# A change to a kernel

A Trainium2 kernel in raw Bass for eight cores. Each change is traced through the code before it is run; then its result is given, and at the end why.

## The inputs

From the reference program:

~~~python
D_MODEL = 1024
BATCH = 1
SEQ = 512
DEPTH = 1
N_META = 16
CHUNK = 64
PAD = CHUNK - N_META
M_HEADS = 4
R_HEADS = 4
HEAD_DIM = D_MODEL // (M_HEADS + R_HEADS)
M_WIDTH = M_HEADS * HEAD_DIM
R_WIDTH = R_HEADS * HEAD_DIM
MIX_WIDTH = M_WIDTH + R_WIDTH
PROJ_WIDTH = 4 * M_WIDTH + 4 * R_WIDTH + 2 * M_HEADS
PEER_HEADS = 8
PEER_KEYS = 128
PEER_EXPERTS = PEER_KEYS * PEER_KEYS
PEER_TOPK = 16
PEER_QDIM = 256
PEER_TOKEN_BLOCK = 256
ROPE_BASE = 10000.0
EPS = 1e-6
kernel_name = "hymba_mlstm_retnet_peer_block"
F32 = jnp.float32
_drawn_inputs = setup_inputs
def setup_inputs(seed: int = 0) -> dict:
    key = jax.random.key(seed)
    ks = jax.random.split(key, 16)
    nrm = jax.random.normal
    x = nrm(ks[0], (BATCH, SEQ, D_MODEL), F32)
    meta_tokens = nrm(ks[1], (N_META, D_MODEL), F32)
    norm1_w = 1.0 + 0.01 * nrm(ks[2], (DEPTH, D_MODEL), F32)
    w_in = nrm(ks[3], (DEPTH, D_MODEL, PROJ_WIDTH), F32) * D_MODEL ** -0.5
    i_bias = 0.1 * nrm(ks[4], (DEPTH, M_HEADS), F32)
    f_bias = jnp.linspace(3.0, 6.0, M_HEADS, dtype=F32)[None, :] + 0.01 * nrm(ks[5], (DEPTH, M_HEADS), F32)
    gate_bias = jnp.concatenate([i_bias, f_bias], axis=-1)
    m_norm_w = 1.0 + 0.01 * nrm(ks[6], (DEPTH, M_WIDTH), F32)
    r_norm_w = 1.0 + 0.01 * nrm(ks[7], (DEPTH, R_WIDTH), F32)
    w_out = nrm(ks[8], (DEPTH, MIX_WIDTH, D_MODEL), F32) * MIX_WIDTH ** -0.5
    norm2_w = 1.0 + 0.01 * nrm(ks[9], (DEPTH, D_MODEL), F32)
    peer_w_query = nrm(ks[10], (DEPTH, D_MODEL, PEER_HEADS * PEER_QDIM), F32) * D_MODEL ** -0.5
    peer_sub_keys = nrm(ks[11], (DEPTH, 2, PEER_KEYS, PEER_QDIM // 2), F32) * (PEER_QDIM // 2) ** -0.5
    peer_w_down = nrm(ks[12], (DEPTH, PEER_EXPERTS, D_MODEL), F32) * D_MODEL ** -0.5
    peer_w_up = nrm(ks[13], (DEPTH, PEER_EXPERTS, D_MODEL), F32) * PEER_HEADS ** -0.5
    final_norm_w = 1.0 + 0.01 * nrm(ks[14], (D_MODEL,), F32)
    return {"x": x, "meta_tokens": meta_tokens, "norm1_w": norm1_w, "w_in": w_in,
            "gate_bias": gate_bias, "m_norm_w": m_norm_w, "r_norm_w": r_norm_w, "w_out": w_out,
            "norm2_w": norm2_w, "peer_w_query": peer_w_query, "peer_sub_keys": peer_sub_keys,
            "peer_w_down": peer_w_down, "peer_w_up": peer_w_up, "final_norm_w": final_norm_w}
def setup_inputs(seed=0):
    import zlib
    import numpy as np
    out = dict(_drawn_inputs(seed))
    spreads = {}
    factors = {'m_norm_w': 23.843, 'r_norm_w': 41.726, 'norm2_w': 21.29, 'final_norm_w': 33.123}
    for name, (base, spread) in spreads.items():
        noise = np.random.default_rng([zlib.crc32(name.encode()), seed]).standard_normal(out[name].shape)
        drawn = base * np.exp(spread * noise) if base else spread * noise
        out[name] = __import__('jax').numpy.asarray(drawn.astype(out[name].dtype))
    for name, factor in factors.items():
        out[name] = (out[name] * factor).astype(out[name].dtype)
    return out
~~~

## The kernel

This version passes the check below. Parts that the changes do not touch are left out, as marked.

~~~python
import math
from contextlib import ExitStack
import concourse.bass as bass
from concourse import mybir
F32 = mybir.dt.float32
F32R = mybir.dt.float32r
F16 = mybir.dt.float16
BF16 = mybir.dt.bfloat16
U32 = mybir.dt.uint32
ALU = mybir.AluOpType
ACT = mybir.ActivationFunctionType
AX = mybir.AxisListType
CORES = 8
P = 128
D = 1024
KD = D // P
SEQ = 512
META = 16
PAD = 16
TOK = PAD + META + SEQ
NQ = SEQ // CORES
MH, RH = 4, 4
NH = MH + RH
HQ = MH * NQ
# ... lines 25 to 31 left out
SMALL = 32
ROWS = [SMALL, P, P, P, P]
KT = len(ROWS)
# ... lines 35 to 38 left out
FIRST_ROWS, SECOND_ROWS, THIRD_ROWS = (slice(n * SMALL, (n + 1) * SMALL) for n in range(3))
STACK = slice(0, 3 * SMALL)
BIG = slice(1, KT)
KHALF = TOK // 2
S_BANK = [4, 6]
U_BANK = [6, 2]
OWN_AT = 288
# ... lines 46 to 53 stand in the diff
G_FIRST = TOK // 2
RING = 8
B_Q = 0
B_KM = B_Q + KD + 1
B_KR_LAST = B_KM + MH
B_KR = [B_KM - 1] + list(range(B_KR_LAST, B_KR_LAST + RH - 1))
B_O = B_KR_LAST + RH - 1
B_V = B_O + KD
B_WO = B_V + NH
B_PQ = B_WO + NH
# ... lines 64 to 68 left out
C_END = C_PAST + NQ
GRING = 9
DRING = 4
# ... lines 72 to 91 stand in the diff
                      keys_in, consts_in, gate_consts, rope_in, ret_in, w_experts, out):
    ctx = ExitStack()
    with ctx:
        def sb(name, shape, dt=F32, scope=ctx):
            return scope.enter_context(nc.sbuf_tensor(name, shape, dt))
        def sem(name):
            return ctx.enter_context(nc.semaphore(name))
# ... lines 99 to 107 left out
        ident = sb("ident", [P, P])
# ... lines 109 to 111 left out
        own_rstd = sb("own_rstd", [P, 2])
# ... lines 113 to 119 left out
        wk_h, wk_l, gain2, h_res, h_gained, fgain, hg = share_place(
            "wk_place", [("wk_h", [P, 2, D], F32R), ("wk_l", [P, 2, D], F32R)],
            [(n, [P, D // 2], F32) for n in ("gain2", "h_res", "h_gained", "fgain")] + [("hg", [P, D], F32)])
        with ExitStack() as mixer_rows:
            xn_h = sb("xn_h", [P, KT, D], F32R, mixer_rows)
            with ExitStack() as region:
                x_cols = sb("x_cols", [P, KD, TOK], scope=region)
# ... lines 127 to 145 stand in the diff
        for i, slot in enumerate(PQ_SLOT):
# ... lines 147 to 153 stand in the diff
            [("gmask", [P, 2, TOPK, NQ], F32), ("diag", [P, DRING, NQ], F32), ("junk2", [P, D // 2], BF16),
             ("query_rows", [P, 2, 2 * P], F32), ("qx", [P, 2, 2 * P], F32), ("sc", [P, 2, 2, NKEY], F32)])
        topv = sb("topv", [P, 2, TOPK])
# ... lines 157 to 173 left out
        rope, xt2, y = share_place("rope_place", [("rope", [P, 2, TOK], F32)], [("xt2", [P, KD // 2, 2, NQ], F32), ("y", [P, NH, NQ], F32)])
        xq = sb("xq", [P, KD, NQ])
        ret = sb("ret", [P, 2, TOK])
        gb = sb("gb", [G_ROWS, 1])
# ... lines 178 to 189 left out
        ps = ctx.enter_context(nc.psum_tensor("ps", [P, 8, 512], F32))
        x_loaded = [sem(f"x_loaded{t}") for t in range(KT)]
# ... lines 192 to 194 left out
        first_loaded, wg_loaded, const_loaded, rope_loaded, ret_loaded, table_loaded = (
            sem(n) for n in ("first_loaded", "wg_loaded", "const_loaded", "rope_loaded", "ret_loaded", "table_loaded"))
# ... lines 197 to 199 left out
        q_rows_ready, q_tr = sem("q_rows_ready"), sem("q_tr")
        wv_loaded = [sem(f"wv_loaded{g}") for g in range(2)]
        w_used, k_hi, k_first, k_lo, k_done, k_turned = (sem(n) for n in ("w_used", "k_hi", "k_first", "k_lo", "k_done", "k_turned"))
        act_step, dve_step = sem("act_step"), sem("dve_step")
        nt_sum, nt_r, nt_rows, nt_hi, nt_lo, xq_ready, own_r_ready, xn_hi, xn_split = (
            sem(n) for n in ("nt_sum", "nt_r", "nt_rows", "nt_hi", "nt_lo", "xq_ready", "own_r_ready", "xn_hi", "xn_split"))
# ... lines 206 to 209 left out
        s_done, p_ready, p_turned, p_hi, p_lo, sr_done, pr_ready, pr_turned, pr_hi, pr_lo = (
            sem(n) for n in ("s_done", "p_ready", "p_turned", "p_hi", "p_lo", "sr_done", "pr_ready", "pr_turned", "pr_hi", "pr_lo"))
# ... lines 212 to 226 left out
        def tile_cols(t):
            return slice(T0[t], T0[t] + ROWS[t])
        def token_rstd(r, t):
            return rstd_rep[0:r, t, 0:1]
        def token_rstd_sq(r, t):
# ... lines 232 to 236 left out
        def pair(j):
            return slice(j * P, (j + 1) * P)
# ... lines 239 to 249 left out
        q_rows = hx[:, :, :].rearrange("p g n -> p (g n)")
        query_part = [ap[:, :, :].rearrange("p g n -> p (g n)") for ap in (hx, tmp, hsq, og)]
        def halves(ap):
# ... lines 253 to 260 stand in the diff
        def _(sp):
            def load_block(b):
                n = ring_use(b)
                if n >= RING:
                    before = RINGED[n - RING]
                    if before == B_KR[0]:
                        sp.wait_ge(k_first, 1)
                    elif before in B_KR:
                        sp.wait_ge(k_lo, B_KR.index(before))
                    else:
                        sp.wait_ge(w_used, blocks_used(before))
                sp.dma_start(raw[:, n % RING, :], w_blocks[b, :, :]).then_inc(w_loaded[n % RING], 16)
            def load_tokens(t):
                sp.dma_start(xf[0:ROWS[t], t, :], x_keys[tile_cols(t), :]).then_inc(x_loaded[t], 16)
            sp.dma_start(gain_col[:, :], gain1_in).then_inc(first_loaded, 16)
            for n in range(KD // 2):
# ... lines 277 to 294 stand in the diff
            for b in range(B_O, B_O + 3):
                load_block(b)
            sp.dma_start(head_gain[:, :, :], head_gain_in).then_inc(table_loaded, 16)
            sp.dma_start(keys_t[:, :, :], keys_in).then_inc(table_loaded, 16)
            for b in range(B_O + 3, B_V):
                load_block(b)
            sp.wait_ge(s_done, 2)
            for h in range(NH):
                sp.dma_start(wv[:, h, :], w_blocks[B_V + h, :, :]).then_inc(wv_loaded[h // MH], 16)
            sp.dma_start(h_res[:, :], x_own_in).then_inc(res_loaded, 16)
            sp.dma_start(gain2[:, :], gain2_in).then_inc(res_loaded, 16)
            sp.dma_start(fgain[:, :], final_gain).then_inc(res_loaded, 16)
            for b in range(B_WO, B_PQ):
                load_block(b)
            def load_queries(i):
                for n in range(4):
                    sp.dma_start(query_place(i)[:, n, :], w_blocks[B_PQ + 4 * i + n, :, :]).then_inc(pq_loaded[i], 16)
            sp.wait_ge(pa_done, KD // 2)
            load_queries(0)
            sp.wait_ge(w_used, blocks_used(B_V + MH - 1))
            load_queries(2)
            sp.wait_ge(pa_done, 2 * (KD // 2))
            load_queries(1)
            sp.wait_ge(w_used, blocks_used(B_WO - 1))
            load_queries(3)
            sp.wait_ge(f_dve, 1)
            sp.dma_start(out[:, 0:512], hg[0:NQ, 0:512]).then_inc(stored, 16)
            sp.wait_ge(stored, 32)
        @block.gpsimd
        def _(pool):
            def split_low(h):
                pool.wait_ge(k_hi, h + 1)
                nc.gpsimd.tensor_tensor(wk_l[:, h % 2, :], raw[:, ring_use(B_KR[h]) % RING, :], wk_h[:, h % 2, :].bitcast(F32),
                                        ALU.subtract).then_inc(k_lo, 1)
            nc.gpsimd.memset(ident[:, :], 1.0).then_inc(ident_ready, 1)
# ... lines 330 to 336 left out
            for n in range(PAIRS * TOPK):
# ... lines 338 to 342 left out
                if 2 * n == PQ_SLOT[1]:
                    pool.wait_ge(w_used, blocks_used(B_PQ + 7))
# ... lines 345 to 350 left out
        def _(act):
            own = [0]
            def link(ins):
                own[0] += 1
                ins.then_inc(act_step, 1)
                act.wait_ge(act_step, own[0])
            nc.scalar.preload_act_table_set("natural_log_exp_and_others")
            def high_cols(k):
# ... lines 359 to 362 left out
                nc.scalar.mul(xt_h[:, k, :], x_cols[:, k, :], gain_col[:, k:k + 1]).then_inc(nt_hi, 1)
            def token_sums(n):
# ... lines 365 to 371 stand in the diff
                act.wait_ge(nt_sum, KT)
                for r, ts in ((P, BIG), (SMALL, slice(0, 1))):
                    last = nc.scalar.activation(sums[0:r, ts], sums[0:r, ts], ACT.Ln, bias=EPS, scale=1.0 / D)
                link(last)
                for r, ts in ((P, BIG), (SMALL, slice(0, 1))):
                    count = ts.stop - ts.start
                    nc.scalar.activation(rstd_sq[0:r, ts], sums[0:r, ts], ACT.Exp, scale=-1.0).then_inc(nt_r, 1)
                    nc.scalar.activation(rstd_rep[0:r, ts, :], sums[0:r, ts].unsqueeze(2).broadcast_to([r, count, MH]), ACT.Exp, scale=-0.5).then_inc(nt_r, 1)
            def high_rows(n):
                t = NORM_OF[n]
                act.wait_ge(x_loaded[t], 16)
                if t == 0:
                    nc.scalar.copy(xn_h[SECOND_ROWS, t, :], xf[FIRST_ROWS, t, :])
                nc.scalar.copy(xn_h[0:ROWS[t], t, :], xf[0:ROWS[t], t, :]).then_inc(xn_hi, 1)
            def split_high(h):
                b = ring_use(B_KR[h])
                act.wait_ge(w_loaded[b % RING], 16 * (b // RING + 1))
                if h >= 2:
                    act.wait_ge(k_done, h - 1)
                nc.scalar.copy(wk_h[:, h % 2, :], raw[:, b % RING, :]).then_inc(k_hi, 1)
# ... lines 392 to 397 left out
                    act.wait_ge(wg_loaded, 16)
                    nc.scalar.copy(wg_split[:, :, 0, :], wg[:, :, :]).then_inc(wg_hi, 1)
# ... lines 400 to 417 stand in the diff
            for t in range(KT):
                bank, at = ROWS_AT[t]
                nc.scalar.copy(rstd_row[:, tile_cols(t)], ps[0:MH, bank, at:at + ROWS[t]])
            for dst, bank in ((slice(0, G_FIRST), 6), (slice(G_FIRST, TOK), 7)):
                for gate, row in ((gf, F_ROW), (gi, 0)):
# ... lines 423 to 436 stand in the diff
                act.wait_ge(qr_done, b + 1)
                nc.scalar.copy(query_part[b], ps[:, QP_BANK + b, :]).then_inc(qr_ready, 1)
            for b in range(4):
                high_qp(b)
            def decay(j):
                act.wait_ge(u_done, j + 1)
                nc.scalar.activation(halves(prob[:, j, :]), both(U_BANK[j]), ACT.Exp, bias=own_col[:, j:j + 1]).then_inc(d_exp, 1)
            act.wait_ge(u_done, 1)
            link(nc.scalar.copy(own_col[:, 0:2], ps[:, U_BANK[0] + 1, OWN_AT:OWN_AT + 2]))
# ... lines 446 to 458 stand in the diff
                for k in range(2 * b, 2 * b + 2):
                    ins = nc.scalar.mul(paT[:, g, k, :], ps[:, PX_BANKS[g][b], (k % 2) * HQ:(k % 2 + 1) * HQ], gain_col[:, k:k + 1])
                ins.then_inc(pa_ready, 1)
            def head_rstd(g):
                act.wait_ge(mean_ready, g + 1)
                for j in range(2):
                    last = nc.scalar.activation(hsq[:, g, pair(j)], hx[:, g, pair(j)], ACT.Square, bias=hstat[:, g, 1, j:j + 1],
                                                accum_out=hstat[:, g, 2, j:j + 1])
                link(last)
                link(nc.scalar.activation(hstat[:, g, 2, :], hstat[:, g, 2, :], ACT.Ln, bias=EPS, scale=1.0 / P))
                nc.scalar.activation(hstat[:, g, 3, :], hstat[:, g, 2, :], ACT.Exp, scale=-0.5).then_inc(hr_ready, 1)
# ... lines 470 to 482 stand in the diff
            head_rstd(0)
            read_weighted(1, 1)
# ... lines 485 to 489 left out
            def read_side(s):
                if s == 0:
                    act.wait_ge(side_done, 1)
                else:
                    act.wait_ge(w_used, blocks_used(B_PQ + 3))
# ... lines 495 to 498 left out
            def read_query(i):
                act.wait_ge(w_used, blocks_used(B_PQ + 4 * i + 3))
# ... lines 501 to 514 left out
            nc.scalar.activation(out_halves(junk2[:, :]), sums_of_both, ACT.Square, accum_out=sums[:, KT:KT + 1]).then_inc(h_squared, 1)
# ... lines 516 to 529 left out
            def expert_diagonal(i, k):
# ... lines 531 to 537 left out
                nc.scalar.mul(diag[:, n % DRING, :], gmask[:, i % 2, k, :], acts[:, i, k:k + 1]).then_inc(diag_ready, 1)
# ... lines 539 to 550 left out
            nc.scalar.activation(junk2[:, :], ps[:, 6, :], ACT.Square, accum_out=sums[:, KT + 2:KT + 3]).then_inc(y_squared, 1)
            act.wait_ge(y_summed, 1)
            link(nc.scalar.activation(sums[:, KT + 3:KT + 4], ps[:, 7, 0:1], ACT.Ln, bias=EPS, scale=1.0 / D))
            nc.scalar.activation(rstd[:, KT + 1:KT + 2], sums[:, KT + 3:KT + 4], ACT.Exp, scale=-0.5).then_inc(f_r, 1)
            act.wait_ge(f_dve, 1)
            nc.scalar.dma_start(out[:, 512:D], hg[NQ:P, 0:512]).then_inc(stored, 16)
        @block.vector
        def _(dve):
# ... lines 559 to 564 left out
            def link(ins):
                step(ins)
                behind()
            def low_cols(k):
                dve.wait_ge(nt_hi, k + 1)
                nc.vector.scalar_tensor_tensor(xt_l[:, k, :], x_cols[:, k, :], gain_col[:, k:k + 1], xt_h[:, k, :].bitcast(F32),
                                               ALU.mult, ALU.subtract).then_inc(nt_lo, 1)
            def low_tokens(n):
                t = NORM_OF[n]
                dve.wait_ge(xn_hi, n + 1)
                low_rows = xn_h[THIRD_ROWS, t, :] if t == 0 else xn_l[:, t, :]
                nc.vector.tensor_tensor(low_rows, xf[0:ROWS[t], t, :], xn_h[0:ROWS[t], t, :].bitcast(F32), ALU.subtract).then_inc(xn_split, 1)
            for k in range(KD):
                low_cols(k)
                if k == 1:
                    dve.wait_ge(wg_hi, 1)
                    nc.vector.tensor_tensor(wg_split[:, :, 1, :], wg[:, :, :], wg_split[:, :, 0, :].bitcast(F32), ALU.subtract).then_inc(wg_lo, 1)
            dve.wait_ge(k_hi, 1)
# ... lines 583 to 590 stand in the diff
                nc.vector.tensor_tensor(two_tiles(qp_l, b), ps[:, QP_BANK + b, :], two_tiles(qp_h, b).bitcast(F32), ALU.subtract).then_inc(qp_lo, 1)
            def turn_keys(h):
                slot = h % 2
                dve.wait_ge(k_done, h + 1)
                if h >= 2:
                    dve.wait_ge(sr_done, 1)
                src = ps[:, 2 * slot:2 * slot + 2, 0:KHALF]
                for a, b in ((high, low), (low, high)):
# ... lines 599 to 609 stand in the diff
            for dst, bank in ((slice(0, G_FIRST), 6), (slice(G_FIRST, TOK), 7)):
                for gate, row in ((gf, F_ROW), (gi, 0)):
                    part = slice(G_ROWS + row, G_ROWS + row + MH)
                    last = nc.vector.tensor_tensor(gate[:, dst], gate[:, dst], ps[part, bank, 0:dst.stop - dst.start], ALU.add)
            link(last)
            link(nc.vector.tensor_tensor(g_rows[:, 0:2, :], g_rows[:, 0:2, :], rstd_row.unsqueeze(1).broadcast_to([MH, 2, TOK]), ALU.mult))
# ... lines 616 to 628 stand in the diff
                                        rope[src, 1, OWN].unsqueeze(1).broadcast_to([P // 2, RH, NQ]), ALU.mult)
            link(nc.vector.tensor_tensor(per_head(qrot[:, :]), per_head(qT[:, 1, :]), rope[:, 0, OWN].unsqueeze(1).broadcast_to([P, RH, NQ]), ALU.mult))
            nc.vector.tensor_tensor(qrot[:, :], qrot[:, :], prob[:, 0, 0:HQ], ALU.add).then_inc(rot_ready, 1)
            past = consts[:, C_PAST:C_PAST + NQ]
            def weigh_memory(j):
                dve.wait_ge(d_exp, j + 1)
                link(nc.vector.tensor_tensor(prob[:, j, OWN], prob[:, j, OWN], past, ALU.mult))
                dve.wait_ge(s_done, j + 1)
                nc.vector.scalar_tensor_tensor(halves(prob[:, j, :]), both(S_BANK[j]), SCALE, halves(prob[:, j, :]), ALU.mult, ALU.mult,
                                               accum_out=hsum[:, j:j + 1]).then_inc(p_ready, 1)
# ... lines 639 to 652 stand in the diff
                for j in range(2):
                    values = ps[:, V_BANK[g], pair(j)]
                    scale, by = (rden[:, j:j + 1], og[:, 0, pair(j)]) if g == 0 else (1.0, consts[:, C_ONE:C_ONE + P])
                    last = nc.vector.scalar_tensor_tensor(hx[:, g, pair(j)], values, scale, by, ALU.mult, ALU.mult, accum_out=hstat[:, g, 0, j:j + 1])
                link(last)
                nc.vector.tensor_scalar(hstat[:, g, 1, :], hstat[:, g, 0, :], -1.0 / P, None, ALU.mult).then_inc(mean_ready, 1)
# ... lines 659 to 663 left out
            def head_outputs(g):
                dve.wait_ge(hr_ready, g + 1)
                behind()
                nc.vector.tensor_tensor(by_pair(tmp[:, g, :]), by_pair(tmp[:, g, :]), hstat[:, g, 3, :].unsqueeze(2).broadcast_to([P, 2, P]),
                                        ALU.mult).then_inc(yn_ready, 1)
            dve.wait_ge(ret_loaded, 16)
            weigh_retention(0)
# ... lines 671 to 676 stand in the diff
            dve.wait_ge(g_log, 1)
            nc.vector.tensor_tensor(gi, gi, rstd_row, ALU.add).then_inc(g_u, 1)
            turn_keys(3)
            weigh_memory(0)
            weigh_memory(1)
            weigh_retention(1)
            dve.wait_ge(floor_ready, 1)
            dve.wait_ge(p_ready, 2)
# ... lines 685 to 698 stand in the diff
            head_outputs(1)
            dve.wait_ge(res_loaded, 48)
            for half in range(2):
                if half == 0:
                    dve.wait_ge(out_first, 1)
                else:
                    dve.wait_ge(w_used, blocks_used(B_PQ - 1))
                cols = slice(half * 2 * P, (half + 1) * 2 * P)
                nc.vector.tensor_tensor(h_gained[:, cols], ps[:, OUT_BANK[half], 0:2 * P], gain2[:, cols], ALU.mult).then_inc(hg_ready, 1)
# ... lines 708 to 711 left out
            def route(i):
# ... lines 713 to 729 left out
                if i == 0:
                    nc.vector.tensor_tensor(eidx[:, 0, 0:1], topf[:, 0, 0:1], topf[:, 1, 0:1], ALU.add).then_inc(best_routed, 1)
# ... lines 732 to 750 left out
                nc.vector.tensor_tensor(dist[:, i, :], tv[:, :], tv[:, 0:1].broadcast_to([P, TOPK]), ALU.subtract).then_inc(dist_ready, 1)
                behind()
                experts(i, 1)
            def experts(i, half):
# ... lines 755 to 765 left out
                done = 1 if i == half == 0 else 0
                nc.vector.tensor_copy(eidx[:, i, half * TOP8 + done:(half + 1) * TOP8], sel[:, half, done:TOP8]).then_inc(routed, 1)
# ... lines 768 to 772 left out
            def gate_mask(i):
# ... lines 774 to 779 left out
                nc.vector.tensor_tensor(gmask[:, i % 2, :, :], consts[:, C_MASK:C_MASK + NQ].unsqueeze(1).broadcast_to(full),
                                        gates[:, i, :].unsqueeze(2).broadcast_to(full), ALU.mult).then_inc(gated, 1)
# ... lines 782 to 793 left out
            nc.vector.scalar_tensor_tensor(hg[:, 0:512], ps[:, 6, :], rstd[:, KT + 1:KT + 2], fgain[:, :], ALU.mult, ALU.mult).then_inc(f_dve, 1)
        @block.tensor
        def _(pe):
# ... lines 797 to 800 left out
            def block_of(b):
                n = ring_use(b)
                if B_V <= b < B_WO:
                    pe.wait_ge(wv_loaded[(b - B_V) // MH], 16 * MH)
                    return wv[:, b - B_V, :]
                if b >= B_PQ:
                    i, part = divmod(b - B_PQ, 4)
# ... lines 808 to 811 left out
            def own_columns_times(b0, bank, ks):
                for k in ks:
                    w = block_of(b0 + k)
                    for half in range(2):
                        ins = nc.tensor.matmul(column_tile(bank, half), xq[:, k, :], w[:, half * 512:(half + 1) * 512], start=k == 0, stop=k == KD - 1)
                    ins.then_inc(w_used, 1)
            pe.wait_ge(wg_lo, 1)
            for k in range(KD):
                pe.wait_ge(nt_lo, k + 1)
# ... lines 821 to 824 left out
            def retention_keys(h, cs=range(2)):
                pe.wait_ge(*((k_lo, h) if h else (k_first, 1)))
                if h >= 2:
                    pe.wait_ge(k_turned, h - 1)
                for c in cs:
                    cols = slice(c * KHALF, (c + 1) * KHALF)
                    for k in range(KD):
                        w = slice(k * P, (k + 1) * P)
                        ins = three(ps[:, 2 * (h % 2) + c, 0:KHALF], (wk_h[:, h % 2, w], wk_l[:, h % 2, w]), (xt_h[:, k, cols], xt_l[:, k, cols]),
                                    k == 0, k == KD - 1)
                if cs[-1] == 1:
# ... lines 836 to 841 stand in the diff
            for t in range(KT):
                r = ROWS[t]
                bank, at = ROWS_AT[t]
                nc.tensor.matmul(ps[0:MH, bank, at:at + r], rstd_rep[0:r, t, :], ident[0:r, 0:r], start=True, stop=True)
            bank, at = OWN_RSTD_AT
            last_half = slice(OWN0, OWN0 + NQ)
# ... lines 848 to 856 stand in the diff
                ins = nc.tensor.transpose(ps[:, QT_BANK, h * P:(h + 1) * P], q_rows[:, h * P:(h + 1) * P], ident[:, :])
            ins.then_inc(q_tr, 1)
            retention_keys(3, range(1, 2))
            def retention_scores(j):
                if j == 0:
                    pe.wait_ge(rot_ready, 1)
                else:
                    pe.wait_ge(k_turned, RH)
# ... lines 865 to 872 left out
            turned = [block_of(B_KM + h) for h in range(MH)]
            pe.wait_ge(q_ready, 1)
            for j in range(2):
                if j == 1:
                    pe.wait_ge(pr_ready, 1)
                for half in range(2):
                    for odd in range(2):
                        h = 2 * j + odd
                        ins = nc.tensor.matmul(column_tile(QP_BANK + 2 * j + half, odd), qT[:, 0, h * NQ:(h + 1) * NQ], turned[h][:, half * 512:(half + 1) * 512],
                                               start=True, stop=True)
# ... lines 883 to 890 stand in the diff
                    at = (k % 2) * HQ + j * P
                    part, in_part = query_part[2 * j + k // 4], slice(k % 4 * P, (k % 4 + 1) * P)
# ... lines 893 to 899 stand in the diff
                    for k in range(KD):
                        if j == c == 0 and k % 2 == 0:
                            pe.wait_ge(qp_lo, k // 2 + 1)
                        ins = three(ps[:, S_BANK[j] + c, 0:KHALF], (qp_h[:, k, pair(j)], qp_l[:, k, pair(j)]), (xt_h[:, k, cols], xt_l[:, k, cols]),
                                    k == 0, k == KD - 1)
                ins.then_inc(s_done, 1)
            def spread_gates(j):
                if j == 1:
                    pe.wait_ge(k_turned, RH)
                else:
                    pe.wait_ge(qp_lo, 4)
                    pe.wait_ge(g_u, 1)
                    for odd in range(2):
                        part = slice(odd * NQ, (odd + 1) * NQ)
                        for n in range(2):
                            at = OWN_AT + 2 * n
                            nc.tensor.matmul(ps[part, U_BANK[0] + 1, at:at + 2], own_rows[:, n, :], ident[0:MH, odd:MH:2], start=True, stop=True)
                at = TOK + 2 * j * P + NQ
# ... lines 918 to 942 stand in the diff
                        pe.wait_ge(*before[k])
                    w = slice(k * P, (k + 1) * P)
                    at = (k % 2) * HQ
                    out_ap = ps[:, PX_BANKS[g][k // 2], at:at + HQ]
                    nc.tensor.matmul(out_ap, xn_h[STACK, 0, w], p_h[STACK, 0, :], start=True, stop=False)
                    for t in range(1, KT):
                        ins = three(out_ap, (xn_h[:, t, w], xn_l[:, t, w]), (p_h[:, t, :], p_l[:, t, :]), False, t == KT - 1)
                    if k % 2 == 1:
                        ins.then_inc(pa_done, 1)
            def head_values(g):
# ... lines 953 to 961 left out
                ins.then_inc(w_used, MH)
            def turn_heads(g):
                pe.wait_ge(yn_ready, g + 1)
                for j in range(2):
                    ins = nc.tensor.transpose(ps[:, Y_BANK, g * HQ + j * P:g * HQ + (j + 1) * P], tmp[:, g, pair(j)], ident[:, :])
                ins.then_inc(y_tr, 1)
            def residual(bank):
# ... lines 969 to 980 stand in the diff
            weighted_tokens(1, pr_h, pr_l, range(2, KD))
            turn_heads(0)
            pe.wait_ge(res_loaded, 48)
            for group in range(2):
                for half in range(2):
                    nc.tensor.matmul(column_tile(OUT_BANK[group], half)[:, 0:2 * P], ident[:, half * NQ:(half + 1) * NQ],
                                     h_res[:, group * 2 * P:(group + 1) * 2 * P], start=True, stop=False)
            head_values(1)
            def out_rows(h, group):
# ... lines 990 to 993 left out
                if group == 1:
                    ins.then_inc(w_used, 1)
# ... lines 996 to 1014 left out
            def first_query(part, side, ks):
                pe.wait_ge(xt2_second if part else xt2_first, 1)
# ... lines 1017 to 1023 left out
            def turn_first(side):
                pe.wait_ge(query_read, side + 1)
                nc.tensor.transpose(turned_query(0, side), query_rows[:, 0, side * P:(side + 1) * P], ident[:, :]).then_inc(q_turned, 1)
            def expert_query(i):
                for part in range(2):
# ... lines 1029 to 1033 left out
                    ins.then_inc(w_used, 2)
            def turn_queries(i):
                pe.wait_ge(query_read, i + 2)
                for half in range(2):
                    nc.tensor.transpose(turned_query(i, half), query_rows[:, i % 2, half * P:(half + 1) * P], ident[:, :]).then_inc(q_turned, 1)
# ... lines 1039 to 1050 left out
            first_query(1, 1, all_k[2:]).then_inc(w_used, 4)
# ... lines 1052 to 1054 left out
            nc.tensor.matmul(ps[:, 7, 1:2], consts[:, C_MASK:C_MASK + 2 * NQ], sums[:, KT:KT + 1], start=True, stop=True).then_inc(h_summed, 1)
            for half in range(2):
                part = slice(half * NQ, (half + 1) * NQ)
                nc.tensor.matmul(ps[:, 1 - half, :], consts[part, C_MASK:C_MASK + 2 * NQ], h_gained[part, :], start=True, stop=True).then_inc(doubled, 1)
# ... lines 1059 to 1081 left out
            nc.tensor.matmul(ps[:, 7, 0:1], consts[:, C_MASK:C_MASK + 2 * NQ], sums[:, KT + 2:KT + 3], start=True, stop=True).then_inc(y_summed, 1)
def shape_constants(np):
# ... lines 1084 to 1091 left out
    ret = np.zeros((2, NQ, RH // 2, TOK), f32)
# ... lines 1093 to 1096 left out
    gate_consts, rope = [], []
# ... lines 1098 to 1109 left out
        rope.append(np.stack([np.cos(ang), sin], axis=1).astype(f32))
    return consts, ret.reshape(P, RH // 2, TOK), gate_consts, rope
def kernel(x, meta_tokens, norm1_w, w_in, gate_bias, m_norm_w, r_norm_w, w_out, norm2_w,
# ... lines 1113 to 1126 left out
    part = [w_in0[:, n * MH * P:(n + 1) * MH * P] for n in range(8)]
# ... lines 1128 to 1133 left out
    consts, ret, gate_consts, rope = shape_constants(np)
# ... lines 1135 to 1167 left out
~~~

## The check

Each version is built for the chip and then run in the instruction-level simulator with its race detector on. The run must end, and the outputs must be finite and agree with the reference within bounds. A version can fail by a data race, a semaphore race, a deadlock, NaN or inf, wrong values, a read of memory that it has not written, or a refusal by the build. The simulator fills memory that was never written with NaN and refuses most reads of bytes that still belong to an earlier tile.

## Change 1, to the kernel above

~~~diff
--- before.py
+++ after.py
@@ -46,8 +46,8 @@
 ROWS_AT = [(6, KHALF), (6, KHALF + SMALL), (7, KHALF), (5, 0), (5, P)]
 OWN_RSTD_AT = (5, 2 * P)
 R_BANK = [6, 4]
-TURN_BANK = 6
-TURN_SMALL = 4
+TURN_BANK = [6, 2]
+TURN_SMALL = [4, 5]
 NORM_OF = [KT - 1] + list(range(KT - 1))
 F_ROW = 32
 G_ROWS = 2 * F_ROW
@@ -72,20 +72,21 @@
 WARM_FROM = PH // 2 * TOPK - 8
 WARM_BANK = 5
 QP_BANK = 4
-PX_BANKS = [[2, 3, 0, 1], [5, 7, 6, 4]]
+PX_BANKS = [[1, 6, 7, 0], [2, 3, 4, 5]]
 O_BANK = 0
 Q_BANK = 4
 QT_BANK = 5
-V_BANK = [2, 1]
-Y_BANK = 3
+V_BANK = [6, 1]
+Y_BANK = 7
 OUT_BANK = [0, 2]
 FIRST_BANK = [4, 5]
-PQ_SLOT = [14, 10]
+PR_AT = 4 * D
+PQ_SLOT = [10, 14]
 def gather_at(i, k):
     return i * TOPK + k
 def blocks_used(b):
     return b + 1 if b < B_KM else b if b < B_KR_LAST else b + 1 - RH
-RINGED = [*B_KR[:3], *range(B_Q, B_Q + KD), B_KR[3], *range(B_KM, B_KM + MH), *range(B_O, B_V), *range(B_WO, B_PQ)]
+RINGED = [*B_KR[:3], *range(B_Q, B_Q + 4), B_KR[3], *range(B_Q + 4, B_Q + KD), *range(B_KM, B_KM + MH), *range(B_O, B_V), *range(B_WO, B_PQ)]
 def ring_use(b):
     return RINGED.index(b) if b in RINGED else None
 def mixer_peer_kernel(nc, x_keys, x_turned, x_own_in, w_blocks, w_gates, gate_bias, head_gain_in, gain1_in, gain2_in, final_gain,
@@ -127,19 +128,21 @@
             xn_l = sb("xn_l", [P, KT, D], F32R, mixer_rows)
             with ExitStack() as region:
                 xf = sb("xf", [P, KT, D], scope=region)
-                junk = sb("junk", [P, D], scope=region)
                 wg = sb("wg", [P, KD, G_ROWS], scope=region)
                 wg_split = sb("wg_split", [P, KD, 2, G_ROWS], F32R, region)
             with ExitStack() as region:
-                krot = sb("krot", [P, 2, TOK], scope=region)
-                pr_h = sb("pr_h", [P, KT, HQ], F32R, region)
-                pr_l = sb("pr_l", [P, KT, HQ], F32R, region)
-                kshift = sb("kshift", [P, 2, TOK], scope=region)
-                prob = sb("prob", [P, 2, TOK], scope=region)
                 with ExitStack() as inner:
                     g_rows = sb("g_rows", [MH, 5, TOK], scope=inner)
-                pm_h = sb("pm_h", [P, KT, HQ], F32R, region)
-                pm_l = sb("pm_l", [P, KT, HQ], F32R, region)
+                with ExitStack() as inner:
+                    pm_h = sb("pm_h", [P, KT, HQ], F32R, inner)
+                    pm_l = sb("pm_l", [P, KT, HQ], F32R, inner)
+                sb("behind_gates", [P, 5 * TOK], scope=region)
+                prob = sb("prob", [P, 2, TOK], scope=region)
+                sb("behind_prob", [P, PR_AT - 7 * TOK], scope=region)
+                pr_h = sb("pr_h", [P, KT, HQ], F32R, region)
+                krot = sb("krot", [P, 2, TOK], scope=region)
+                kshift = sb("kshift", [P, 2, TOK], scope=region)
+                pr_l = sb("pr_l", [P, KT, HQ], F32R, region)
         with ExitStack() as region:
             rows = sb("rows", [P, GRING, 2, D], scope=region)
         pq_early = []
@@ -147,7 +150,7 @@
             with ExitStack() as region:
                 sb(f"before_pq{i}", [P, slot, D], scope=region)
                 pq_early.append(sb(f"pq{i}", [P, 4, D], scope=region))
-        sb("row_place", [P, 2 * KT * D + max(4 * TOK + 5 * KT * HQ, 11 * TOK + 2 * KT * HQ, (KT + 2) * D + 3 * KD * G_ROWS)])
+        sb("row_place", [P, 2 * KT * D + max(PR_AT + 4 * TOK + 2 * KT * HQ, (KT + 2) * D + 3 * KD * G_ROWS)])
         qp_h, qp_l, paT, gmask, diag, junk2, query_rows, qx, sc = share_place(
             "qp_place", [("qp_h", [P, KD, HQ], F32R), ("qp_l", [P, KD, HQ], F32R)],
             [("paT", [P, 2, KD, HQ], F32)],
@@ -253,8 +256,11 @@
             return ap.rearrange("p (c n) -> p c n", c=2)
         def both(bank):
             return ps[:, bank:bank + 2, 0:KHALF]
-        turned_big = ps[:, TURN_BANK:TURN_BANK + 2, :].rearrange("p b (t n) -> p (b t) n", n=HQ)
-        turned_small = ps[FIRST_ROWS, TURN_SMALL, 0:HQ]
+        def turned_tile(g, t):
+            if t == 0:
+                return ps[FIRST_ROWS, TURN_SMALL[g], 0:HQ]
+            return ps[:, TURN_BANK[g] + (t - 1) // 2, (t - 1) % 2 * HQ:((t - 1) % 2 + 1) * HQ]
+        junk = x_cols[:, :, :].rearrange("p k t -> p (k t)")[:, 0:D]
         def two_tiles(ap, b):
             return ap[:, 2 * b:2 * b + 2, :].rearrange("p k n -> p (k n)")
         @block.sync
@@ -277,18 +283,18 @@
                 sp.dma_start(x_cols[:, 2 * n:2 * n + 2, :], x_turned[:, 2 * n:2 * n + 2, :]).then_inc(xt_loaded[n], 16)
                 if n == 0:
                     sp.dma_start(wg[:, :, :], w_gates).then_inc(wg_loaded, 16)
+                if n == 2:
+                    load_block(B_KR[0])
             sp.dma_start(gb[:, :], gate_bias).then_inc(gb_loaded, 16)
-            load_block(B_KR[0])
             load_block(B_KR[1])
+            sp.dma_start(rope[:, :, :], rope_in).then_inc(rope_loaded, 16)
+            load_block(B_KR[2])
             sp.dma_start(consts[:, :], consts_in).then_inc(const_loaded, 16)
             sp.dma_start(gconst[:, :], gate_consts).then_inc(const_loaded, 16)
             for t in NORM_OF:
                 load_tokens(t)
-            sp.dma_start(rope[:, :, :], rope_in).then_inc(rope_loaded, 16)
-            load_block(B_KR[2])
-            for b in range(B_Q, B_Q + KD):
+            for b in (*range(B_Q, B_Q + 4), B_KR[3], *range(B_Q + 4, B_Q + KD)):
                 load_block(b)
-            load_block(B_KR[3])
             sp.dma_start(ret[:, :, :], ret_in).then_inc(ret_loaded, 16)
             for b in range(B_KM, B_KM + MH):
                 load_block(b)
@@ -365,7 +371,10 @@
                 t = NORM_OF[n]
                 r = ROWS[t]
                 act.wait_ge(x_loaded[t], 16)
-                if n >= 1:
+                if n == 0:
+                    act.wait_ge(nt_hi, KD)
+                    act.wait_ge(nt_lo, KD)
+                else:
                     act.wait_ge(nt_sum, n)
                 nc.scalar.activation(junk[0:r, :], xf[0:r, t, :], ACT.Square, accum_out=sums[0:r, t:t + 1]).then_inc(nt_sum, 1)
             def token_rstds():
@@ -400,18 +409,18 @@
             split_high(0)
             split_high(1)
             token_sums(0)
+            high_rows(0)
             token_sums(1)
-            high_rows(0)
-            token_sums(2)
+            split_high(2)
             high_rows(1)
-            token_sums(3)
-            token_sums(4)
+            for n in range(2, KT):
+                token_sums(n)
+                high_rows(n)
             token_rstds()
-            for n in range(2, KT):
-                high_rows(n)
-            split_high(2)
+            split_high(3)
             gi, gf, gt, rstd_row = (g_rows[:, n, :] for n in (0, 1, 2, 4))
             act.wait_ge(nt_rows, 1)
+            act.wait_ge(xn_split, KT)
             bank, at = OWN_RSTD_AT
             nc.scalar.copy(own_rstd[:, 0:1], ps[:, bank, at:at + 1]).then_inc(own_r_ready, 1)
             nc.scalar.activation(own_rstd[:, 1:2], ps[:, bank, at:at + 1], ACT.Copy, scale=-1.0).then_inc(own_r_ready, 1)
@@ -423,14 +432,13 @@
                     part = slice(row, row + MH)
                     last = nc.scalar.copy(gate[:, dst], ps[part, bank, 0:dst.stop - dst.start])
             last.then_inc(g_hi, 1)
+            act.wait_ge(own_r_ready, 2)
+            act.wait_ge(w_used, KD)
+            nc.scalar.mul(q_rows, ps[:, Q_BANK, :], own_rstd[:, 0:1]).then_inc(q_rows_ready, 1)
             act.wait_ge(g_an, 1)
             link(nc.scalar.activation(gt, gt, ACT.Exp))
             nc.scalar.activation(gt, gt, ACT.Ln, bias=1.0).then_inc(g_ln, 1)
             nc.scalar.activation(rstd_row, rstd_row, ACT.Ln).then_inc(g_log, 1)
-            act.wait_ge(own_r_ready, 2)
-            act.wait_ge(w_used, KD)
-            nc.scalar.mul(q_rows, ps[:, Q_BANK, :], own_rstd[:, 0:1]).then_inc(q_rows_ready, 1)
-            split_high(3)
             act.wait_ge(q_tr, 1)
             nc.scalar.copy(qT[:, :, :].rearrange("p g (h q) -> p h g q", q=NQ), ps[:, QT_BANK, :].rearrange("p (h g q) -> p h g q", g=2, q=NQ)).then_inc(q_ready, 1)
             for b in range(4):
@@ -446,13 +454,12 @@
             nc.scalar.activation(own_col[:, 2:4], ps[:, U_BANK[0] + 1, OWN_AT + 2:OWN_AT + 4], ACT.Exp, scale=-1.0).then_inc(floor_ready, 1)
             decay(0)
             decay(1)
-            def high_probs(dst, turned, done, weight):
+            def high_probs(g, dst, turned, done, weight):
                 act.wait_ge(turned, 1)
                 for t in range(1, KT):
-                    ins = nc.scalar.mul(dst[:, t, :], turned_big[:, t - 1, :], weight(P, t))
-                ins.then_inc(done, 1)
+                    nc.scalar.mul(dst[:, t, :], turned_tile(g, t), weight(P, t)).then_inc(done, 1)
                 for part in (THIRD_ROWS, FIRST_ROWS):
-                    ins = nc.scalar.mul(dst[part, 0, :], turned_small, weight(SMALL, 0))
+                    ins = nc.scalar.mul(dst[part, 0, :], turned_tile(g, 0), weight(SMALL, 0))
                 ins.then_inc(done, 1)
             def read_weighted(g, b):
                 act.wait_ge(pa_done, 4 * g + b + 1)
@@ -470,13 +477,13 @@
             def read_heads(g):
                 act.wait_ge(y_tr, g + 1)
                 nc.scalar.copy(y[:, g * MH:(g + 1) * MH, :].rearrange("p h q -> p (h q)"), ps[:, Y_BANK, g * HQ:(g + 1) * HQ]).then_inc(y_ready, 1)
+            high_probs(0, pm_h, p_turned, p_hi, token_rstd)
             act.wait_ge(w_used, blocks_used(B_V - 1))
             nc.scalar.activation(og[:, :, :].rearrange("p g n -> p (g n)"), ps[:, O_BANK, :], ACT.Exp, scale=own_rstd[:, 1:2])
             nc.scalar.mul(tmp[:, 1, :], ps[:, O_BANK, HQ:2 * HQ], own_rstd[:, 0:1]).then_inc(o_ready, 1)
-            high_probs(pm_h, p_turned, p_hi, token_rstd)
+            high_probs(1, pr_h, pr_turned, pr_hi, token_rstd_sq)
             read_weighted(0, 0)
             read_weighted(0, 1)
-            high_probs(pr_h, pr_turned, pr_hi, token_rstd_sq)
             read_weighted(0, 2)
             read_weighted(0, 3)
             read_weighted(1, 0)
@@ -583,8 +590,6 @@
             nc.vector.tensor_tensor(wk_l[:, 0, :], raw[:, ring_use(B_KR[0]) % RING, :], wk_h[:, 0, :].bitcast(F32), ALU.subtract).then_inc(k_first, 1)
             dve.wait_ge(nt_lo, KD)
             nc.vector.tensor_tensor(xq[:, :, :], xt_h[:, :, OWN].bitcast(F32), xt_l[:, :, OWN].bitcast(F32), ALU.add).then_inc(xq_ready, 1)
-            for n in range(KT):
-                low_tokens(n)
             low, high = slice(0, P // 2), slice(P // 2, P)
             def low_qp(b):
                 dve.wait_ge(qp_hi, b + 1)
@@ -599,11 +604,15 @@
                     nc.vector.tensor_tensor(halves(kshift[b, slot, :]), src[a], halves(rope[a, 1, :]), ALU.mult)
                 link(nc.vector.tensor_tensor(halves(krot[:, slot, :]), src, halves(rope[:, 0, :]), ALU.mult))
                 nc.vector.tensor_tensor(krot[:, slot, :], krot[:, slot, :], kshift[:, slot, :], ALU.add).then_inc(k_turned, 1)
+            dve.wait_ge(rope_loaded, 16)
+            turn_keys(0)
+            for n in range(3):
+                low_tokens(n)
+            turn_keys(1)
+            for n in range(3, KT):
+                low_tokens(n)
             gi, gf, gt, one, rstd_row = (g_rows[:, n, :] for n in range(5))
             live = gconst[:, 0:TOK]
-            dve.wait_ge(rope_loaded, 16)
-            dve.wait_ge(xn_split, KT)
-            turn_keys(0)
             dve.wait_ge(g_hi, 1)
             dve.wait_ge(gb_loaded, 16)
             dve.wait_ge(const_loaded, 32)
@@ -616,13 +625,10 @@
             link(nc.vector.tensor_scalar(gf, gf, gb[F_ROW:F_ROW + MH, :], None, ALU.add))
             nc.vector.scalar_tensor_tensor(gt, gf, -1.0, gf, ALU.mult, ALU.min).then_inc(g_an, 1)
             link(nc.vector.memset(one, 1.0))
-            turn_keys(1)
             dve.wait_ge(g_ln, 1)
             link(nc.vector.scalar_tensor_tensor(gf, gf, 0.0, gt, ALU.min, ALU.subtract))
             link(nc.vector.tensor_tensor(gf, gf, live, ALU.mult))
             link(nc.vector.tensor_tensor_scan(gt, one, gf, 0.0, ALU.mult, ALU.add))
-            link(nc.vector.scalar_tensor_tensor(gi, gi, gb[0:MH, :], gt, ALU.add, ALU.subtract))
-            link(nc.vector.tensor_tensor(gi, gi, live, ALU.mult))
             dve.wait_ge(q_ready, 1)
             for src, dst in ((high, low), (low, high)):
                 nc.vector.tensor_tensor(per_head(prob[dst, 0, 0:HQ]), per_head(qT[src, 1, :]),
@@ -639,14 +645,13 @@
             def weigh_retention(j):
                 dve.wait_ge(sr_done, j + 1)
                 nc.vector.scalar_tensor_tensor(halves(ret[:, j, :]), both(R_BANK[j]), SCALE, halves(ret[:, j, :]), ALU.mult, ALU.mult).then_inc(pr_ready, 1)
-            def low_probs(dst_h, dst_l, done_h, done_l, weight):
-                dve.wait_ge(done_h, 1)
+            def low_probs(g, dst_h, dst_l, done_h, done_l, weight):
                 for t in range(1, KT):
-                    ins = nc.vector.scalar_tensor_tensor(dst_l[:, t, :], turned_big[:, t - 1, :], weight(P, t), dst_h[:, t, :].bitcast(F32),
-                                                         ALU.mult, ALU.subtract)
-                ins.then_inc(done_l, 1)
-                dve.wait_ge(done_h, 2)
-                nc.vector.scalar_tensor_tensor(dst_h[SECOND_ROWS, 0, :], turned_small, weight(SMALL, 0), dst_h[FIRST_ROWS, 0, :].bitcast(F32),
+                    dve.wait_ge(done_h, t)
+                    nc.vector.scalar_tensor_tensor(dst_l[:, t, :], turned_tile(g, t), weight(P, t), dst_h[:, t, :].bitcast(F32),
+                                                   ALU.mult, ALU.subtract).then_inc(done_l, 1)
+                dve.wait_ge(done_h, KT)
+                nc.vector.scalar_tensor_tensor(dst_h[SECOND_ROWS, 0, :], turned_tile(g, 0), weight(SMALL, 0), dst_h[FIRST_ROWS, 0, :].bitcast(F32),
                                                ALU.mult, ALU.subtract).then_inc(done_l, 1)
             def head_sums(g):
                 dve.wait_ge(w_used, blocks_used(B_V + MH * (g + 1) - 1))
@@ -671,6 +676,8 @@
             turn_keys(2)
             for b in range(4):
                 low_qp(b)
+            link(nc.vector.scalar_tensor_tensor(gi, gi, gb[0:MH, :], gt, ALU.add, ALU.subtract))
+            link(nc.vector.tensor_tensor(gi, gi, live, ALU.mult))
             link(nc.vector.tensor_tensor_scan(gf, one, gi, 0.0, ALU.mult, ALU.max))
             nc.vector.tensor_scalar(own_rows[:, 0, :], gf[:, OWN], -1.0, None, ALU.mult)
             nc.vector.tensor_tensor(own_rows[:, 1, :], gf[:, OWN], gt[:, OWN], ALU.add)
@@ -685,14 +692,14 @@
             link(nc.vector.scalar_tensor_tensor(hden[:, :], hsum[:, :], -1.0, hsum[:, :], ALU.mult, ALU.max))
             link(nc.vector.tensor_tensor(hden[:, :], hden[:, :], own_col[:, 2:4], ALU.max))
             link(nc.vector.reciprocal(rden[:, :], hden[:, :]))
-            low_probs(pm_h, pm_l, p_hi, p_lo, token_rstd)
+            low_probs(0, pm_h, pm_l, p_hi, p_lo, token_rstd)
             dve.wait_ge(table_loaded, 32)
             dve.wait_ge(o_ready, 1)
             link(nc.vector.tensor_scalar(og[:, :, :], og[:, :, :], 1.0, None, ALU.add))
             link(nc.vector.reciprocal(og[:, :, :], og[:, :, :]))
             link(nc.vector.tensor_tensor(og[:, 1, :], og[:, 1, :], tmp[:, 1, :], ALU.mult))
             link(nc.vector.tensor_tensor(og[:, 1, :], og[:, 1, :], head_gain[:, 1, :], ALU.mult))
-            low_probs(pr_h, pr_l, pr_hi, pr_lo, token_rstd_sq)
+            low_probs(1, pr_h, pr_l, pr_hi, pr_lo, token_rstd_sq)
             head_sums(0)
             head_outputs(0)
             head_sums(1)
@@ -836,6 +843,7 @@
                     ins.then_inc(k_done, 1)
             retention_keys(0)
             retention_keys(1)
+            retention_keys(2)
             pe.wait_ge(ident_ready, 3)
             pe.wait_ge(nt_r, 4)
             pe.wait_ge(const_loaded, 32)
@@ -848,9 +856,7 @@
             nc.tensor.matmul(ps[:, bank, at:at + 1], consts[last_half, C_MASK:C_MASK + 2 * NQ], rstd_rep[last_half, KT - 1, 0:1],
                              start=True, stop=True).then_inc(nt_rows, 1)
             pe.wait_ge(xq_ready, 1)
-            own_columns_times(B_Q, Q_BANK, range(0, 4))
-            retention_keys(2)
-            own_columns_times(B_Q, Q_BANK, range(4, KD))
+            own_columns_times(B_Q, Q_BANK, range(KD))
             retention_keys(3, range(0, 1))
             pe.wait_ge(q_rows_ready, 1)
             for h in range(MH):
@@ -883,8 +889,6 @@
                     ins.then_inc(qr_done, 1)
             pe.wait_ge(qr_done, 4)
             pe.sem_inc(w_used, MH)
-            pe.wait_ge(k_turned, 3)
-            own_columns_times(B_O, O_BANK, range(0, 2))
             pe.wait_ge(qr_ready, 4)
             for k in range(KD):
                 for j in range(2):
@@ -893,7 +897,8 @@
                     ins = nc.tensor.transpose(ps[:, QP_BANK + k // 2, at:at + P], part[:, in_part], ident[:, :])
                 if k % 2 == 1:
                     ins.then_inc(qp_done, 1)
-            own_columns_times(B_O, O_BANK, range(2, 3))
+            pe.wait_ge(k_turned, 3)
+            own_columns_times(B_O, O_BANK, range(0, 3))
             def memory_scores(j):
                 for c in range(2):
                     cols = slice(c * KHALF, (c + 1) * KHALF)
@@ -918,25 +923,27 @@
                 for c in range(2):
                     ins = nc.tensor.matmul(ps[:, U_BANK[j] + c, 0:KHALF], gconst[:, at:at + P], g_rows[:, 0, c * KHALF:(c + 1) * KHALF], start=True, stop=True)
                 ins.then_inc(u_done, 1)
-            def turn_probs(rows_of, turned_done):
-                for t in range(KT):
+            def turn_probs(g, rows_of, turned_done):
+                for t in (*range(1, KT), 0):
                     for j in range(2):
-                        out_ap = turned_small[:, pair(j)] if t == 0 else turned_big[:, t - 1, pair(j)]
-                        ins = nc.tensor.transpose(out_ap, rows_of[:, j, tile_cols(t)], ident[:, :])
+                        ins = nc.tensor.transpose(turned_tile(g, t)[:, pair(j)], rows_of[:, j, tile_cols(t)], ident[:, :])
                 ins.then_inc(turned_done, 1)
             pe.wait_ge(const_loaded, 32)
             memory_scores(0)
             spread_gates(0)
-            own_columns_times(B_O, O_BANK, range(3, 5))
+            own_columns_times(B_O, O_BANK, range(3, 4))
+            spread_gates(1)
+            own_columns_times(B_O, O_BANK, range(4, 5))
             pe.wait_ge(d_exp, 1)
             memory_scores(1)
-            spread_gates(1)
             pe.wait_ge(p_ready, 1)
             retention_scores(1)
-            own_columns_times(B_O, O_BANK, range(5, KD))
+            own_columns_times(B_O, O_BANK, range(5, 6))
             pe.wait_ge(p_ready, 2)
             pe.wait_ge(pr_ready, 2)
-            turn_probs(prob, p_turned)
+            turn_probs(0, prob, p_turned)
+            turn_probs(1, ret, pr_turned)
+            own_columns_times(B_O, O_BANK, range(6, KD))
             def weighted_tokens(g, p_h, p_l, ks, before={}):
                 for k in ks:
                     if k in before:
@@ -969,12 +976,11 @@
                 for half in range(2):
                     nc.tensor.matmul(column_tile(bank, half), ident[:, half * NQ:(half + 1) * NQ], h_res[:, :], start=True, stop=False)
             pe.wait_ge(xn_split, KT)
-            pe.wait_ge(p_lo, 2)
+            pe.wait_ge(p_lo, KT)
             weighted_tokens(0, pm_h, pm_l, range(KD // 2))
-            turn_probs(ret, pr_turned)
             pe.wait_ge(o_ready, 1)
             weighted_tokens(0, pm_h, pm_l, range(KD // 2, KD))
-            pe.wait_ge(pr_lo, 2)
+            pe.wait_ge(pr_lo, KT)
             weighted_tokens(1, pr_h, pr_l, range(2))
             pe.wait_ge(o_ready, 1)
             head_values(0)
~~~

### Trace

**1. Hunks in order.**
- TURN_BANK becomes [6,2] and TURN_SMALL [4,5]. PX_BANKS is [[1,6,7,0],[2,3,4,5]], V_BANK is [6,1], Y_BANK is 7, PR_AT is 4096, PQ_SLOT is [10,14]. KR3 moves into the middle of RINGED.
- SBUF: `junk` is dropped, and krot, kshift, prob, pr and pm are re-placed around g_rows. row_place grows.
- `turned_tile(g, t)` replaces turned_big/turned_small, and `junk` becomes the first 1024 words of x_cols.
- SP: order of KR0, KR1, rope, KR2 and KR3.
- ACT: `nt_hi`/`nt_lo` waits in token_sums(0), interleaved high_rows, a new `xn_split` wait, q_rows earlier, `p_hi`/`pr_hi` once per tile.
- DVE: turn_keys(0) and (1) around low_tokens, gi arithmetic later, low_probs per tile.
- PE: retention_keys(2) earlier, B_O pieces moved, spread_gates(1) earlier, both turn_probs together, waits for KT.

**2. Is the new layout free of live overlap?** After xn_l, counted in words: xf 0–5119, wg 5120–5631, wg_split 5632–6655. On the other side: g_rows 0–2719, pm_h 0–1279, pm_l 1280–2559, prob 2720–3807, filler 288, pr_h 4096–5375, krot 5376–6463, kshift 6464–7551, pr_l 7552–8831. The maximum is 4096+2176+2560 = 8832, against 8704 before. That is 512 bytes more; the full total cannot be formed. g_rows lies on xf, and ACT first writes it after `act.wait_ge(xn_split, KT)`. krot lies on wg/wg_split, and turn_keys(0) waits `k_done` 1, which PE raises after the gate matmuls. prob is first written after g_hi. No fault here.

**3. Does pm damage g_rows?** The last reader of g_rows is spread_gates(1), which PE now issues before turn_probs(0). Matmuls complete in program order, so `p_turned` 1 covers it. pm_l follows p_hi. Closed.

**4. The borrowed junk.** x_cols starts where xn_l starts. Junk words 0–1023 equal xn_l[:,0,:], which is never used, since t == 0 sends its low part to xn_h[THIRD_ROWS]. Reads of x_cols end by nt_hi 8 and nt_lo 8, both awaited for n == 0. Later uses wait nt_sum n. DVE writes xn_l only for t ≥ 1, from word 1024. The new write is ordered.

**5. Query places.** pq0 covers region words 0–4095 (pm, prob) and loads after pa_done 4. pq1 covers 4096–8191 (pr_h, krot, kshift, part of pr_l) and loads after pa_done 8. Gathers use 2048 words: n=5,6 hit pq0 and n=7,8 hit pq1. The n=7 wait is `blocks_used(B_PQ + 7)`. For pq0, best_routed needs both sides, and read_side(1) waits w_used for B_PQ+3. Some gather lines are left out.

**6. Ring.** Uses: KR0–2 = 0–2, Q0–3 = 3–6, KR3 = 7, Q4–7 = 8–11, KM = 12–15, O = 16–23. Q4 waits k_first, Q5 waits k_lo 1, Q6 waits k_lo 2, Q7 waits w_used 1, KM3 waits k_lo 3, O0–3 wait w_used 5–8, O4–7 wait 9–12. k_lo 2 needs split_high(2), which needs k_done 1 and two token tiles loaded earlier. KR3 needs no slot wait, and split_high(3) waits k_done 2. No cycle forms.

**7. Could PE's earlier retention_keys(2) stall?** It waits k_lo 2 and k_turned 1. turn_keys(0) needs rope, now loaded early, and k_done 1. DVE then needs xn_hi 1–3, and ACT supplies these without nt_rows. turn_keys(1) needs k_done 2, then low_tokens complete xn_split 5. ACT's nt_rows follows. q_rows_ready now precedes g_an, and neither depends on the other. Progress holds.

**8. Delayed gi.** After `tensor_tensor_scan(gt, ...)`, gt stays unchanged. The two gi links run after low_qp and before the scan into gf and the g_log addition. Values are the same.

**9. Banks up to the transposes.** spread_gates(1) writes banks 2,3 after k_turned 4. memory_scores(1) takes 6,7 after d_exp 1, which follows ACT's own_col reads. retention_scores(1) takes 4,5 after p_ready 1. turn_probs(0) writes 6,7,4 and turn_probs(1) writes 2,3,5 after p_ready 2 and pr_ready 2. decay(1)'s read of 2,3 precedes p_ready 2. Ordered.

**10. Is reading per tile still bank-safe?** In `turned_tile(0, t)`, t=1 gives bank 6 columns 0–255 and t=2 gives bank 6 columns 256–511; t=3 and t=4 share bank 7. ACT runs `nc.scalar.mul(dst[:, t, :], turned_tile(g, t), ...).then_inc(done, 1)`. After t=1, p_hi is 1 and ACT goes straight to t=2, reading bank 6. DVE passes `dve.wait_ge(done_h, t)` with t=1 and reads bank 6 too, on all 128 partitions. Nothing holds ACT's t=2 behind DVE's t=1. Before the change one increment followed all four large tiles, so DVE entered the banks only after ACT had left them. The Trainium skill's PSUM page states that two engines on the same bank and quadrant collide even read against read and at disjoint columns, with wrong data for colliding readers. t=3 and t=4 repeat this in bank 7, and group 1 in banks 2 and 3.

**11. Could something else separate them?** DVE may arrive late after rden and find p_hi already 4; that is timing, not order. For group 1, DVE has og arithmetic between, also only timing. No semaphore runs from DVE's low part back to ACT's next tile. The small tile is safe: DVE waits KT.

**12. Counts.** p_hi: 4 + 1 = 5. p_lo: 4 + 1 = 5. PE waits KT = 5. Exact.

**13. Later banks.** weighted_tokens(0) uses 1 and 6 after p_lo 5, then 7 and 0 after o_ready. Group 1 uses 2–5 after pr_lo 5. The residual writes bank 2 while read_weighted(1,0) reads it; ACT issues that before head_rstd(0), and hr_ready, yn_ready 1, turn_heads(0) order it. Y_BANK 7 follows the same chain. V_BANK[0]=6 is PX_BANKS[0][1]; the pa_ready waits in head_values are left out, so nothing is concluded.

**14. Weighing.** Layout, ring, counts and progress hold. The remaining fault is step 10's unordered ACT and DVE accesses to one PSUM bank, met first in group 0. The values would otherwise be right, so if the detector accepts two reads of one bank, the version should pass. Forecast: a PSUM bank conflict.

Verdict before the run: it fails with a data race (chance of passing: 46 in 100).

### Result

The version failed with a data race.

~~~text
PsumBankConflict: PSUM bank conflict (core 0): DVE READ(ps) and the earlier Activation READ(ps) both use PSUM bank 6, partitions 0-31, and nothing orders them: the earlier instruction is Activation instruction #60 and engine DVE is only synchronized with Activation instructions through #59.
Prior Instruction I-543 : ACT Activation out=[dt.float32r@pm_h_set+512:[[1280, 128], [1, 256]]] in=[dt.float32@ps_set+3328:[[4096, 128], [1, 256]], 0, dt.float32@rstd_rep_set+8:[[20, 128], [1, 1]], 0] func=ActivationFunctionType.Identity  update:S[p_hi]++1
Current Instruction I-1124 : DVE TensorScalarPtr wait:S[p_hi]>=1 out=[dt.float32r@pm_l_set+256:[[1280, 128], [1, 256]]] in=[dt.float32@ps_set+3072:[[4096, 128], [1, 256]], dt.float32@rstd_rep_set+4:[[20, 128], [1, 1]], dt.float32@pm_h_set+256:[[1280, 128], [1, 256]]] op0=AluOpType.mult reverse0=False op1=AluOpType.subtract reverse1=False apply_transpose=False is_tensor_scalar_addr=False is_scalar_tensor_tensor=True is_tensor_tensor_scan=False negate_second_output=False  update:S[p_lo]++1
~~~

## Trying a fix

Step 10 found this fault. Both instructions are group 0's: Activation reads ps_set+3328, tile 2, while DVE reads ps_set+3072, tile 1, after only p_hi 1. Both lie in bank 6. DVE needs the count of the bank's last tile: 2 for tiles 1 and 2, 4 for tiles 3 and 4, in both groups.

~~~diff
--- before.py
+++ after.py
@@ -648,5 +648,5 @@
             def low_probs(g, dst_h, dst_l, done_h, done_l, weight):
                 for t in range(1, KT):
-                    dve.wait_ge(done_h, t)
+                    dve.wait_ge(done_h, t + t % 2)
                     nc.vector.scalar_tensor_tensor(dst_l[:, t, :], turned_tile(g, t), weight(P, t), dst_h[:, t, :].bitcast(F32),
                                                    ALU.mult, ALU.subtract).then_inc(done_l, 1)
~~~

DVE now enters bank 6 at p_hi 2 and bank 7 at 4; group 1 does the same for banks 2 and 3, and the small tiles keep KT. Activation never waits for p_lo or pr_lo inside high_probs, so no cycle appears, and PE still receives five increments. The risk left is a fault that this one hid, likely in the reassigned banks or the left-out pa_ready waits and gather lines. Chance of passing: 79 in 100.

The patched version failed with a data race.

~~~text
PsumBankConflict: PSUM bank conflict (core 0): PE WRITE(ps) and the earlier Activation READ(ps) both use PSUM bank 6, partitions 0-31, and nothing orders them: the earlier instruction is Activation instruction #76 and engine PE is only synchronized with Activation instructions through #74. Two engines may not access one 2048-byte PSUM bank within the same 32-partition quadrant at the same time, reads included and whether or not their bytes overlap (here partitions 0-127 on Activation and 0-63 on PE): the bank is one single-ported RAM per partition and the hardware does not arbitrate. On trn2 the NEFF runs to completion and NRT reports TRAINIUM_NC_ERROR_TYPE_PSUM_COLLISION (NRT_EXEC_COMPLETED_WITH_ERR, code 1004), a colliding read can return corrupted data and a colliding Activation or DVE write is mostly dropped; measured for every pairing of a PE write, an Activation read or write and a DVE read or write in one block, clean across quadrants and across banks. Order the two with a semaphore wait, or put them on different banks. (neuron-cc's scheduler fences such pairs, in a pass conco
~~~

### A second try, on top of the first

The run shows the first fault gone; this one was hidden behind it. Counted from `pm_h` tile 2 as #60, instructions #73 and #74 are `read_weighted(0, 0)`, and #75 and #76 are `read_weighted(0, 1)`, which reads bank 6. The PE write to partitions 0-63 of bank 6 is likely the first of `head_values(0)`, synchronized through #74, hence `pa_ready` 1. The old `V_BANK[0]` equalled `PX_BANKS[0][0]`, bank 2, for which that count sufficed; the change made it bank 6, now `PX_BANKS[0][1]`. The write needs `pa_ready` 2, supplied just before the call. The cut end of the message is not needed. The other reuses are ordered: banks 0, 1 and 7 follow group 0's reads, and bank 2 follows `read_weighted(1, 0)` through `yn_ready`.

~~~diff
--- before.py
+++ after.py
@@ -984,4 +984,5 @@
             weighted_tokens(1, pr_h, pr_l, range(2))
             pe.wait_ge(o_ready, 1)
+            pe.wait_ge(pa_ready, 2)
             head_values(0)
             weighted_tokens(1, pr_h, pr_l, range(2, KD))
~~~

Waiting for `pa_ready` 2 covers Activation #76 before PE reuses bank 6. Activation needs only `pa_done` 2 for it, already supplied by `weighted_tokens(0, pm_h, pm_l, range(KD // 2))`, and high_probs(1) before it needs only `pr_turned`. No cycle or changed count follows. A further fault could still hide in the later bank reuse, the moved query places or the gather waits, some of which are left out. Chance of passing: 83 in 100.

The patched version passed the check.

The run confirms that both added orders suffice for the check; the patched version was not run on a chip. It cures both faults. It gives up DVE's early start inside a bank, and holds all of `head_values(0)` until `pa_ready` 2. That the colliding write belongs to `head_values(0)`, and how its own waits run, was inferred from left-out lines. Exchanging banks 1 and 6 in `PX_BANKS[0]` is another, untested place.

## Why change 1 failed

The deciding rule is that two engines may not use one PSUM bank and quadrant unordered, reads included and at disjoint columns too. It stands on the Trainium skill's PSUM page, which measured ScalarE reads against VectorE reads raising the collision error with wrong data, so on a chip the results could be wrong if the accesses overlap; this was not run here. Before the change, the single increment after all four large tiles protected the first pair.

The second fault falls under the same rule, with a TensorE write against a ScalarE read: a bank and quadrant may be written again only when the write is ordered after the last read there by every other engine. Before the change `V_BANK[0]` was the first bank that `read_weighted` empties, so the first `pa_ready` count covered it. The change made it the second bank emptied, and nothing raised the count to match.

The trace in hindsight. The forecast of a PSUM bank conflict was right, and step 10 decided it. Step 12's counts hold: 4 + 1 = 5. The first result settles step 14's doubt whether the detector accepts two reads of one bank: it refuses them. Step 14 erred in taking step 10's fault for the remaining one: with it mended, the next run met an unordered write to bank 6. Step 13 had left just that bank open, since the `pa_ready` waits in `head_values` are left out. It could have noted that `V_BANK[0]` moved from the first bank of `PX_BANKS[0]` to the second. The patched version adds a wait for `pa_ready` 2 there and passes.

To carry over. When a single completion count is split into one per tile, map each tile to its PSUM bank and check that the consumer's wait covers every tile of that bank that the other engine still has to read, since reads at disjoint columns collide too. When banks are renumbered, check in the same way that each access is ordered after the last use of its new bank, in the same quadrant, by every other engine.
